# A change to a kernel

A Trainium2 kernel in Tile. Each change is traced through the code before it is run; then its result is given, and at the end why.

## The inputs

From the reference program:

~~~python
D_MODEL = 1024
BATCH = 1
SEQ = 512
DEPTH = 1
CHUNK = 64
Q_BLOCK = 128
N_MEM = 256
HEAD_DIM = 64
A_HEADS = 4
A_QK_DIM = HEAD_DIM
A_V_DIM = 2 * HEAD_DIM
B_HEADS = 8
B_DIM = HEAD_DIM
B_LEFT_CHUNKS = 8
B_BAND = B_LEFT_CHUNKS + 1
REL_CLIP = 128
C_HEADS = 4
C_DIM = 128
D_FF = 2816
ROPE_THETA = 10000.0
EPS = 1e-6
NEG = -1e30
N_BRANCH = 3
A_Q = A_HEADS * 2 * A_QK_DIM
A_V = A_HEADS * A_V_DIM
B_W = B_HEADS * B_DIM
C_W = C_HEADS * C_DIM
BRANCH_W = 512
IN_COLS = 2 * A_Q + A_V + 3 * B_W + C_W
kernel_name = "hybrid_streaming_diff_chunk_mem_layer"
_first_inputs = setup_inputs
_narrow_inputs = setup_inputs
~~~

The reference program's inputs, by name, type and shape:

~~~text
x: float32 [1, 512, 1024]
mem: float32 [1, 256, 1024]
ffn1_norm: float32 [1, 1024]
ffn1_wg: float32 [1, 1024, 2816]
ffn1_wu: float32 [1, 1024, 2816]
ffn1_wd: float32 [1, 2816, 1024]
mix_norm: float32 [1, 1024]
w_in: float32 [1, 1024, 3584]
a_q_norm: float32 [1, 64]
a_k_norm: float32 [1, 64]
a_lambda: float32 [1, 4, 64]
a_sub_norm: float32 [1, 128]
b_q_norm: float32 [1, 64]
b_k_norm: float32 [1, 64]
b_rel_bias: float32 [1, 8, 257]
mem_norm: float32 [1, 1024]
w_mem_kv: float32 [1, 1024, 1024]
c_q_norm: float32 [1, 128]
c_k_norm: float32 [1, 128]
w_gate: float32 [1, 1024, 3072]
b_gate: float32 [1, 3072]
w_branch: float32 [1, 3, 512, 1024]
w_out: float32 [1, 1024, 1024]
ffn2_norm: float32 [1, 1024]
ffn2_wg: float32 [1, 1024, 2816]
ffn2_wu: float32 [1, 1024, 2816]
ffn2_wd: float32 [1, 2816, 1024]
final_norm: float32 [1, 1024]
~~~

## The kernel

This version passes the check below. Parts that the changes do not touch are left out, as marked.

~~~python
import math
from contextlib import ExitStack
import numpy as np
import concourse.bass as bass
import concourse.tile as tile
from concourse import mybir
from concourse.masks import make_identity
from concourse._compat import with_exitstack
F32 = mybir.dt.float32
F32R = mybir.dt.float32r
AF = mybir.ActivationFunctionType
ALU = mybir.AluOpType
AX = mybir.AxisListType
PSUM = bass.MemoryType.PSUM
P = 128
D = 1024
S = 512
NT = S // P
ND = D // P
DFF = 2816
NF = DFF // P
NM = 256
NMT = NM // P
EPS = 1e-6
NEG = -1e30
AHEAD = 600
PLAN_C0 = "p2 c.qt p2 c.sc p2 f4 c.sc2 p3 f2 c.qt f2 c.pt f4 c.pv"
PLAN_C = "c.sc f1 p2 u.ot c.ot p2 u.pt c.sc2 p2 u.qt p3 c.qt f1 u.sc f1 c.pt f1 u.pv f1 c.pv"
PLAN_A = "c.sc p2 c.ot c.sc2 p3 u.pt p2 u.qt u.ot p2 c.pt f2 u.sc f1 u.pv c.pv f3"
PLAN_B = "p5 u.pt p2 u.qt u.ot p2 f1 u.sc f1 u.pv f4"
PLAN_END = "p2 u.ot p1 u.pt p1 u.qt f1 u.sc f1 u.pv"
WARM = 32
CHUNKS = (4, 6, 6, 6)
HS = S // 2
LAMBDA_INIT = 0.8 - 0.6 * math.exp(-0.3 * 0)
C_SCALE = 128 ** -0.5
@with_exitstack
def layer_kernel(ctx: ExitStack, tc: tile.TileContext, a: dict, out: bass.AP):
    nc = tc.nc
    base = ctx.enter_context(tc.tile_pool(name="base", bufs=1))
    pp = ctx.enter_context(tc.tile_pool(name="pp", bufs=1, space=PSUM, reuse_waits="tile"))
    BANKS = {"s": 2, "g": 2, "p": 1, "o": 1, "t": 2}
    def f32(ap):
        return ap.bitcast(F32)
    def bank(tag):
        return pp.tile([P, 512], F32, tag=tag, name="ps_" + tag, bufs=BANKS[tag])
    turn = [0]
    def pair():
        tags = (("s", "s"), ("g", "g"), ("p", "o"))[turn[0] % 3]
        turn[0] += 1
        return [bank(t) for t in tags]
    def buf4k(name):
        return base.tile([P, 1024], F32, tag="raw", name=name, bufs=6)
    def split(raw, hi, lo, engine=None):
        nc.scalar.copy(out=hi, in_=raw)
        (engine or nc.vector).tensor_tensor(out=lo, in0=raw, in1=f32(hi), op=ALU.subtract)
    norm_pool = [None]
    def scratch(name):
        if isinstance(norm_pool[0], list):
            parts = norm_pool[0]
            parts.append(parts.pop(0))
            return parts[-1]
        pool, tag, bufs = norm_pool[0]
        return pool.tile([P, 1024], F32, tag=tag, name=name, bufs=bufs)
    def load(src, n):
        raw = buf4k("wraw")[:, :n]
        dst = raw
        if len(src.shape) == 3:
            dst = raw.rearrange("p (a b) -> p a b", a=src.shape[1])
        nc.sync.dma_start(out=dst, in_=src)
        return raw
    def weight(src, n, pool=None, tags=("whi", "wlo"), bufs=4, raw=None, engine=None):
        if raw is None:
            raw = load(src, n)
        hi, lo = ((pool or base).tile([P, 1024], F32R, tag=t, name=t, bufs=bufs)[:, :n] for t in tags)
        split(raw, hi, lo, engine)
        return hi, lo
    def mm3(ps, st, mv, first, last):
        nc.tensor.matmul(ps, lhsT=st[0], rhs=mv[0], start=first, stop=False)
        nc.tensor.matmul(ps, lhsT=st[0], rhs=mv[1], start=False, stop=False)
        return nc.tensor.matmul(ps, lhsT=st[1], rhs=mv[0], start=False, stop=last)
    def tiny(name, n=8, bufs=4):
        return base.tile([P, 8], F32, tag="y_" + name, name=name, bufs=bufs)[:, :n]
    def rsqrt(ms, who=""):
        n = ms.shape[-1]
        rs = tiny("rs" + who, n)
        nc.gpsimd.tensor_tensor(out=rs, in0=ms, in1=mhalf[:, :n], op=ALU.pow)
        return rs
    def rsqrt_mean(ss, n, inv, who):
        ms = tiny("ms" + who, n)
        nc.vector.tensor_scalar(out=ms, in0=ss, scalar1=inv, scalar2=EPS, op0=ALU.mult, op1=ALU.add)
        return rsqrt(ms, who)
    def load_gain(name):
        g = scratch("gain")
        nc.sync.dma_start(out=g, in_=a[name].partition_broadcast(P))
        return g[:, :512], g[:, 512:]
    def square_half(src, dump, ss):
        nc.scalar.activation(out=dump, in_=src, func=AF.Square, scale=1.0 / 32.0, accum_out=ss)
    def norm_half(xn, src, rs, gain, dh):
        d = slice(dh * 512, dh * 512 + 512)
        nc.vector.scalar_tensor_tensor(out=xn[:, d], in0=src[:, d], scalar=rs, in1=gain[dh],
                                       op0=ALU.mult, op1=ALU.mult)
    def transpose_half(xn, hh, hl, t, dh):
        ps = bank("t")
        for k in range(4):
            c = (dh * 4 + k) * P
            nc.tensor.transpose(ps[:, k * P:(k + 1) * P], xn[:, c:c + P], ident)
        cols = slice(t * P, (t + 1) * P)
        split(ps.rearrange("p (k t) -> p k t", k=4), hh[:, dh * 4:dh * 4 + 4, cols], hl[:, dh * 4:dh * 4 + 4, cols])
    def norm_T(src, ss, gain, h, t):
        ms = tiny("ms", 1)
        nc.vector.tensor_scalar(out=ms, in0=ss[:, 0:1], scalar1=EPS, scalar2=ss[:, 1:2], op0=ALU.add, op1=ALU.add)
        rs = rsqrt(ms)
        xn = scratch("xn")
        for dh in range(2):
            norm_half(xn, src, rs, gain, dh)
            transpose_half(xn, h[0], h[1], t, dh)
    def right_pool(name):
        return tc.tile_pool(name=name, bufs=1, side="right", reuse_waits="tile")
    def new_M(pool):
        mh, ml = (pool.tile([P, 7, 4, HS], F32R, name=n) for n in ("mhi", "mlo"))
        return {i: (mh[:, i - 1], ml[:, i - 1]) for i in range(1, 8)}
    quarters = [0]
    def quarter():
        quarters[0] += 1
        return base.tile([P, 1024], F32, tag=("w4", "kx")[quarters[0] % 2], name="quarter", bufs=2)
    def k4(ap):
        return ap.rearrange("p (k t) -> p k t", k=4)
    class Operands:
        def __init__(self, M, raw):
            self.M, self.raw = M, raw
        def rows(self, src, ss, gain, t):
            ms = tiny("ms", 1)
            nc.vector.tensor_scalar(out=ms, in0=ss[:, 0:1], scalar1=EPS, scalar2=ss[:, 1:2], op0=ALU.add, op1=ALU.add)
            rs = rsqrt(ms)
            xn = scratch("xn")
            for dh in range(2):
                norm_half(xn, src, rs, gain, dh)
                ps = bank("t")
                for k in range(4):
                    c = (dh * 4 + k) * P
                    nc.tensor.transpose(ps[:, k * P:(k + 1) * P], xn[:, c:c + P], ident)
                nc.scalar.copy(out=self.raw[dh][:, :, t * P:(t + 1) * P], in_=k4(ps))
            self.combine(t)
        def combine(self, t):
            M, (r0, r1) = self.M, self.raw
            sub = nc.vector.tensor_tensor
            cols, first = slice(t * P, (t + 1) * P), slice(t % 2 * P, (t % 2 + 1) * P)
            def part(i, raw, c):
                split(raw, M[i][0][:, :, c], M[i][1][:, :, c])
            if t < 2:
                part(1, r0[:, :, cols], cols)
                part(2, r1[:, :, cols], cols)
                return
            if t == 2:
                self.t1, self.t2 = k4(quarter()), k4(quarter())
            t1, t2 = self.t1, self.t2
            sub(out=t1[:, :, first], in0=r0[:, :, cols], in1=r0[:, :, first], op=ALU.subtract)
            sub(out=t2[:, :, first], in0=r1[:, :, cols], in1=t1[:, :, first], op=ALU.subtract)
            part(6, t2[:, :, first], first)
            if t == 3:
                lo, hi = slice(0, HS), slice(HS, S)
                split(t1, *M[5])
                t3, t4 = k4(quarter()), k4(quarter())
                sub(out=t3, in0=r1[:, :, hi], in1=r0[:, :, hi], op=ALU.subtract)
                split(t3, *M[7])
                sub(out=t4, in0=r1[:, :, lo], in1=t2, op=ALU.subtract)
                split(t4, *M[4])
                split(r1[:, :, hi], *M[3])
    def squares(src):
        ss = tiny("ss", 2)
        dump = scratch("sq")
        for dh in range(2):
            d = slice(dh * 512, dh * 512 + 512)
            square_half(src[:, d], dump[:, d], ss[:, dh:dh + 1])
        return ss
    Mp = right_pool("M1")
    M1 = new_M(Mp.__enter__())
    memp = tc.tile_pool(name="memp", bufs=1, reuse_waits="tile")
    norm_pool[0] = (memp.__enter__(), "norm", 3)
    x_dram = nc.dram_tensor("x_mid", (S, D), F32, kind="Internal").ap()
    x_sb = base.tile([P, NT, D], F32, tag="xy", name="x_sb")
    x_v = a["x"].rearrange("(t p) d -> p t d", p=P)
    w1_raw = []
    for t in range(NT):
        nc.sync.dma_start(out=x_sb[:, t, :], in_=x_v[:, t, :])
        if t == 0:
            gain1 = load_gain("ffn1_norm")
        elif t < 3:
            w1_raw.append(load(a["ffn1_w1"][0, t - 1], 1024))
    ident = base.tile([P, P], F32, name="ident")
    make_identity(nc, ident)
    identr = base.tile([P, P], F32R, name="identr")
    nc.vector.tensor_copy(out=identr, in_=ident)
    mhalf = base.tile([P, 8], F32, name="mhalf")
    nc.vector.memset(mhalf, -0.5)
    warm = bank("s")
    for _ in range(WARM):
        nc.tensor.transpose(warm[:, 0:P], ident, ident)
    def add_rows(x_sb, acc, t, dh, scale, after=None, after_half=None, sss={}):
        d = slice(dh * 512, dh * 512 + 512)
        nc.vector.scalar_tensor_tensor(out=x_sb[:, t, d], in0=acc, scalar=scale, in1=x_sb[:, t, d],
                                       op0=ALU.mult, op1=ALU.add)
        if after:
            if dh == 0:
                sss[t] = tiny("sst", 2)
            square_half(x_sb[:, t, d], acc, sss[t][:, dh:dh + 1])
            if dh == 1:
                after(t, sss[t])
            elif after_half:
                after_half(t)
    def add_product(x_sb, stat, nk, w, scale, after, rest_tags):
        chunks = [(k, 2) for k in range(0, nk, 2)]
        ntail = 3
        for dh in range(2):
            d = slice(dh * 512, dh * 512 + 512)
            acc = pair() + pair()
            def chunk(c, *where):
                k0, n = c
                src = w[k0 * P:(k0 + n) * P, d].rearrange("(k p) d -> p k d", p=P)
                return weight(src, n * 512, *where)
            def mms(t, c, wc):
                k0, n = c
                for k in range(n):
                    mm3(acc[t], stat(k0 + k, t), (wc[0][:, k * 512:k * 512 + 512], wc[1][:, k * 512:k * 512 + 512]),
                        k0 + k == 0, k0 + k == nk - 1)
# ... lines 227 to 232 left out
            for t in range(NT):
                for c, wc in rest:
                    mms(t, c, wc)
                add_rows(x_sb, acc[t], t, dh, scale, after)
    class Job:
        def __init__(self, prep, run, blocks=1):
            self.prep, self.run, self.blocks = prep, run, blocks
    def run_jobs(jobs, ring):
        made = alive = 0
        for n, job in enumerate(jobs):
            while made < len(jobs) and (made <= n or alive + jobs[made].blocks <= ring):
                alive += jobs[made].blocks
                jobs[made].got = jobs[made].prep() if jobs[made].prep else None
                made += 1
            with tc.manual_schedule(engines={mybir.EngineType.PE}):
                job.run(job.got)
            alive -= job.blocks
    def ffn(pre, x_sb, M, fp, after, raws=None, before_last=None, after_half=None):
        w1 = a[pre + "_w1"]
        wd = a[pre + "_wd"]
        RING = 6
        spot = [0]
        def block(raw):
            spot[0] += 1
            if spot[0] % RING < 4:
                return weight(None, 1024, raw=raw)
            return weight(None, 1024, fp, ("fhi", "flo"), RING - 4, raw=raw)
        def mm7(ps, blk, m, first):
            for j in range(2):
                c = slice(j * HS, (j + 1) * HS)
                for k in range(4):
                    o = slice((j * 4 + k) * P, (j * 4 + k + 1) * P)
                    st, mv = tuple(w[:, o] for w in blk), tuple(v[:, k, :] for v in M[m])
                    for n, (x, y) in enumerate(((st[0], mv[0]), (st[0], mv[1]), (st[1], mv[0]))):
                        nc.tensor.matmul(ps[:, c], lhsT=x, rhs=y, start=first and j + k + n == 0,
                                         stop=k == 3 and n == 2, skip_group_check=True)
        class Item:
            def __init__(self, ft, G, g0, raws):
                self.ft, self.G, self.g0 = ft, G, g0
                self.raws = list(raws or [])
                self.pr = [None, None]
            def raw(self, i):
                while len(self.raws) <= i:
                    n = len(self.raws)
                    self.raws.append(load(w1[self.ft + n // 2, n % 2], 1024))
                return self.raws[i]
            def prep(self, p):
                add = nc.vector.tensor_tensor
                if p == 1:
                    return block(self.raw(0))
                if p == 2:
                    return block(self.raw(1))
                if p == 6:
                    self.s1, self.s2 = quarter(), quarter()
                    add(out=self.s1, in0=self.raw(2), in1=self.raw(3), op=ALU.add)
                    add(out=self.s2, in0=self.s1, in1=self.raw(0), op=ALU.subtract)
                    return block(self.s2)
                if p == 5:
                    got = block(self.s1)
                    self.s4 = quarter()
                    add(out=self.s4, in0=self.raw(1), in1=self.s2, op=ALU.subtract)
                    return got
                if p == 7:
                    s3 = quarter()
                    add(out=s3, in0=self.raw(0), in1=self.raw(2), op=ALU.subtract)
                    return block(s3)
                if p == 4:
                    return block(self.raw(3))
                return block(self.s4)
            def snap(self):
                v = fp.tile([P, 512], F32, tag="snap", name="snap", bufs=3)
                nc.scalar.copy(out=v, in_=self.y)
                return v
            def plus(self, ps, v):
                c = fp.tile([P, 512], F32, tag="cc", name="cc", bufs=3)
                nc.vector.tensor_tensor(out=c, in0=ps, in1=v, op=ALU.add)
                return c
            def gated(self, c, f, th):
                if self.pr[f] is None:
                    self.pr[f] = fp.tile([P, S], F32, tag="pr", name="pr", bufs=3)
                    self.n = 0
                sg = fp.tile([P, HS], F32, tag="sg", name="sg", bufs=2)
                nc.scalar.activation(out=sg, in_=c[:, :HS], func=AF.Silu)
                pr, cols = self.pr[f], slice(th * HS, (th + 1) * HS)
                nc.vector.tensor_tensor(out=pr[:, cols], in0=sg, in1=c[:, HS:], op=ALU.mult)
            def done(self, f):
                split(self.pr[f], *(v[:, self.g0 + f, :] for v in self.G))
            def run(self, p, blk):
                if p == 1:
                    self.y = bank("s")
                    mm7(self.y, blk, 1, True)
                    self.p1 = self.snap()
                elif p == 2:
                    x = bank("g")
                    mm7(x, blk, 2, True)
                    self.gated(self.plus(x, self.p1), 0, 0)
                elif p == 6:
                    mm7(self.y, blk, 6, False)
                    self.u2 = self.snap()
                elif p == 5:
                    self.z = bank("p" if self.ft // 2 % 2 else "o")
                    mm7(self.z, blk, 5, True)
                elif p == 7:
                    mm7(self.y, blk, 7, False)
                    self.u3 = self.snap()
                    self.gated(self.plus(self.z, self.u3), 1, 1)
                elif p == 4:
                    mm7(self.y, blk, 4, False)
                    self.gated(self.y, 1, 0)
                    self.done(1)
                else:
                    mm7(self.z, blk, 3, False)
                    self.gated(self.plus(self.z, self.u2), 0, 1)
                    self.done(0)
        def product(item, p):
            return Job(lambda: item.prep(p), lambda blk: item.run(p, blk))
        ft = 0
        for n, nf in enumerate(CHUNKS):
            last = n == len(CHUNKS) - 1
            G = [fp.tile([P, 6, S], F32R, tag=t, name=t) for t in ("gh", "gl")]
            items = [Item(ft + i, G, i, raws if ft + i == 0 else None) for i in range(0, nf, 2)]
            w = wd[ft * P:(ft + nf) * P, :]
            order = []
            if ft == 0:
                order += [(items[0], 1), (items[0], 2), (items[1], 1), (items[1], 2)]
            else:
                order += [(items[0], 1), (items[0], 2)]
            for i, item in enumerate(items):
                order += [(item, 6), (item, 5), (item, 7)]
                if i + 1 < len(items) and not (ft == 0 and i == 0):
                    order += [(items[i + 1], 1)]
                if ft == 0 and i == 0:
                    order += [(item, 4), (item, 3)]
                elif i + 1 < len(items):
                    order += [(item, 4), (item, 3), (items[i + 1], 2)]
            jobs = [product(*o) for o in order]
            end = [product(items[-1], 4), product(items[-1], 3)]
            z, other = ("p", "o") if (ft + nf) // 2 % 2 == 0 else ("o", "p")
            for dh in range(2):
                d = slice(dh * 512, dh * 512 + 512)
                acc = []
                def chunk(k, d=d):
                    return weight_block(w[k * P:(k + 2) * P, d].rearrange("(k p) d -> p k d", p=P))
                def weight_block(src):
                    return block(load(src, 1024))
                def mms(t, k0, wc, acc, G=G, nf=nf):
                    for k in range(k0, k0 + 2):
                        o = slice((k - k0) * 512, (k - k0) * 512 + 512)
                        mm3(acc[t], tuple(g[:, k, t * P:(t + 1) * P] for g in G), (wc[0][:, o], wc[1][:, o]),
                            k == 0, k == nf - 1)
                def banks(acc, dh=dh, z=z, other=other):
                    acc.extend(bank(t) for t in (("g", "g", "s", other) if dh == 0 else ("s", z, "g", "g")))
                if dh == 0 or not last:
                    def run(wc, k, acc=acc, mms=mms, banks=banks, nf=nf, dh=dh, last=last):
                        if k == 0:
                            banks(acc)
                        for t in range(NT):
                            mms(t, k, wc, acc)
                            if k == nf - 2:
                                add_rows(x_sb, acc[t], t, dh, 0.5, after if last else None, after_half)
                    for k in range(0, nf, 2):
                        jobs.append(Job(lambda k=k, chunk=chunk: chunk(k), lambda wc, k=k, run=run: run(wc, k)))
                        if dh == 0 and k == 0:
                            jobs += end
                else:
# ... lines 398 to 403 left out
                    for t in range(NT):
                        for i, wc in enumerate(ws):
                            mms(t, 2 * i, wc, acc)
                        add_rows(x_sb, acc[t], t, dh, 0.5, after)
            run_jobs(jobs, RING)
            ft += nf
    def new_G_as_raw(fp):
        return [fp.tile([P, 6, S], F32R, tag=t, name=t).bitcast(F32)[:, 0:4, :] for t in ("gh", "gl")]
    fpool = tc.tile_pool(name="ffn1", bufs=1, reuse_waits="tile")
# ... lines 413 to 417 left out
    def mem_rows():
# ... lines 419 to 421 left out
        mix_in["h"] = tuple(p.tile([P, ND, S], F32R, name=n) for n in ("hh", "hl"))
        mix_in["mTp"] = right_pool("mTp")
        p = mix_in["mTp"].__enter__()
        mix_in["mT"] = [p.tile([P, ND, NM], F32R, name=n) for n in ("mh", "ml")]
        gain = load_gain("mem_norm")
        for t in range(NMT):
            mt = scratch("mt")
            nc.sync.dma_start(out=mt, in_=a["mem"][t * P:(t + 1) * P, :])
            norm_T(mt, squares(mt), gain, mix_in["mT"], t)
    def row_mix(t, ss):
        if t == 0:
            mix_in["g"] = load_gain("mix_norm")
        norm_T(x_sb[:, t, :], ss, mix_in["g"], mix_in["h"], t)
        nc.sync.dma_start(out=x_dram[t * P:(t + 1) * P, :], in_=x_sb[:, t, :])
    ffn("ffn1", x_sb, M1, fp, row_mix, raws=w1_raw, before_last=mem_rows)
    h2, mT = mix_in["h"], mix_in["mT"]
    fpool.__exit__(None, None, None)
    memp.__exit__(None, None, None)
    memp = tc.tile_pool(name="memw", bufs=1, reuse_waits="tile")
    mem_pool = memp.__enter__()
    def heads(ap, n):
        return ap.rearrange("p (h d) -> p h d", h=n)
    def rows_product(acc, actT, w, c0, **where):
        for c in range(4):
            wc = weight(w[c * 256:(c + 1) * 256, c0:c0 + 512].rearrange("(k p) n -> p k n", p=P), 1024, **where)
            for t, ps in enumerate(acc):
                for j in range(2):
                    k, o = 2 * c + j, slice(j * 512, j * 512 + 512)
                    mm3(ps, tuple(m[:, k, t * P:(t + 1) * P] for m in actT), (wc[0][:, o], wc[1][:, o]),
                        k == 0, k == ND - 1)
        return acc
    def head_norm(src, dst, sq):
        nh, hd = src.shape[1], src.shape[2]
        nc.scalar.activation(out=sq, in_=src, func=AF.Square)
        ss = tiny("hss", nh)
        nc.vector.tensor_reduce(out=ss, in_=sq, axis=AX.X, op=ALU.add)
        rs = rsqrt_mean(ss, nh, 1.0 / hd, "h")
        nc.vector.tensor_tensor(out=dst, in0=src, in1=rs.unsqueeze(2).broadcast_to([P, nh, hd]), op=ALU.mult)
    def norm4(ps, yn, sq, gain):
        head_norm(heads(ps, 4), heads(yn, 4), heads(sq, 4))
        v = heads(yn, 4)
        nc.vector.tensor_tensor(out=v, in0=v, in1=gain.unsqueeze(1).broadcast_to([P, 4, 128]), op=ALU.mult)
        return yn
    def heads_T(yn, dst, cols):
        ps = bank("t")
        for h in range(4):
            nc.tensor.transpose(ps[:, h * P:(h + 1) * P], yn[:, h * P:(h + 1) * P], ident)
        split(heads(ps, 4), dst[0][:, :, cols], dst[1][:, :, cols])
    mem_w = dict(pool=mem_pool, tags=("mwh", "mwl"), bufs=2)
    gck, gcq = (mem_pool.tile([P, P], F32, name="gc" + n) for n in "kq")
    for g, n in ((gck, "k"), (gcq, "q")):
        nc.sync.dma_start(out=g, in_=a[f"c_{n}_norm"].partition_broadcast(P))
    mkT = [base.tile([P, 4, NM], F32R, tag="w4", name=n, bufs=2) for n in ("mkh", "mkl")]
    mk_ps = rows_product([bank("s") for _ in range(NMT)], mT, a["w_mem_kv"], 0, **mem_w)
    for t in range(NMT):
        yn = mem_pool.tile([P, 512], F32, tag="mk", name="mk", bufs=3)
        sq = mem_pool.tile([P, 512], F32, tag="mk", name="mksq", bufs=3)
        heads_T(norm4(mk_ps[t], yn, sq, gck), mkT, slice(t * P, (t + 1) * P))
    cq_ps = rows_product([bank(t) for t in ("p", "g", "g", "o")], h2, a["w_in"], 3072)
    y_sb = base.tile([P, ND, S], F32, tag="xy", name="y_sb")
    c_rows = y_sb[:, ND - NT:, :]
    for t in range(NT):
        sq = mem_pool.tile([P, 512], F32, tag="mk", name="cqsq", bufs=3)
        norm4(cq_ps[t], c_rows[:, t, :], sq, gcq)
    lam = mem_pool.tile([P, 512], F32, tag="mk", name="lam", bufs=3)
    la = lam[:, 0:256].rearrange("p (u v d) -> p u v d", u=2, v=2)
    nc.sync.dma_start(out=la, in_=a["a_lambda"].rearrange("(u v) d -> u v d", u=2).partition_broadcast(P))
    lp = heads(lam[:, 256:384], 2)
    nc.vector.tensor_tensor(out=lp, in0=la[:, :, 0, :], in1=la[:, :, 1, :], op=ALU.mult)
    le = base.tile([P, 4], F32, name="le")
    nc.vector.tensor_reduce(out=le[:, 0:2], in_=lp, axis=AX.X, op=ALU.add)
    nc.scalar.activation(out=le[:, 0:2], in_=le[:, 0:2], func=AF.Exp)
    nlam = le[:, 2:3]
    nc.vector.tensor_scalar(out=nlam, in0=le[:, 1:2], scalar1=-LAMBDA_INIT, scalar2=le[:, 0:1],
                            op0=ALU.add, op1=ALU.subtract)
    mv_ps = rows_product([bank("s") for _ in range(NMT)], mT, a["w_mem_kv"], 512, **mem_w)
    mv = base.tile([P, NMT, 512], F32, tag="kx", name="mv", bufs=2)
# ... lines 499 to 503 left out
    mix_o = tc.tile_pool(name="mixo", bufs=1, reuse_waits="tile")
    mo = mix_o.__enter__()
    mix = tc.tile_pool(name="mix", bufs=1, reuse_waits="tile")
    mp = mix.__enter__()
    def bcast(name, src, n):
        g = mp.tile([P, n], F32, name=name)
        nc.sync.dma_start(out=g, in_=src.partition_broadcast(P))
        return g
    gsub = bcast("gsub", a["a_sub_norm"], 128)
    nc.vector.tensor_scalar(out=gsub, in0=gsub, scalar1=1.0 - LAMBDA_INIT, scalar2=None, op0=ALU.mult)
    gb = mp.tile([P, 2, 64], F32, name="gb")
    ga = mp.tile([P, 2, 64], F32, name="ga")
    for g, pre in ((ga, "a"), (gb, "b")):
        nc.sync.dma_start(out=g[:, 0, :], in_=a[pre + "_q_norm"].partition_broadcast(P))
        nc.sync.dma_start(out=g[:, 1, :], in_=a[pre + "_k_norm"].partition_broadcast(P))
        nc.vector.tensor_scalar(out=g[:, 0, :], in0=g[:, 0, :], scalar1=0.125, scalar2=None, op0=ALU.mult)
    cg = mp.tile([P, NT, 2, 64], F32, name="cg")
    sg = mp.tile([P, NT, 2, 64], F32, name="sg")
    rope = a["rope"].rearrange("(t p) c j -> p t c j", p=P)
    for c in range(2):
        nc.sync.dma_start(out=cg[:, :, c, :], in_=rope[:, :, 0, :])
        nc.sync.dma_start(out=sg[:, :, c, :], in_=rope[:, :, 1, :])
        nc.gpsimd.tensor_tensor(out=cg[:, :, c, :], in0=cg[:, :, c, :],
                                in1=ga[:, c, :].unsqueeze(1).broadcast_to([P, NT, 64]), op=ALU.mult)
        for hf in range(2):
            o, i = slice(hf * 32, hf * 32 + 32), slice(32 - hf * 32, 64 - hf * 32)
            nc.gpsimd.tensor_tensor(out=sg[:, :, c, o], in0=sg[:, :, c, o],
                                    in1=ga[:, c, i].unsqueeze(1).broadcast_to([P, NT, 32]), op=ALU.mult)
    hb = mp.tile([P, 24], F32, name="hb")
    with nc.allow_non_contiguous_dma(reason="3072 words, once"):
        nc.sync.dma_start(out=hb, in_=a["b_gate"].rearrange("(n p) -> p n", p=P))
    nc.vector.tensor_scalar(out=hb, in0=hb, scalar1=0.5, scalar2=None, op0=ALU.mult)
    def p_tile(name):
        return mp.tile([P, 512], F32, tag="p", name=name, bufs=4)
    def pT_tile(name):
        return mp.tile([P, 512], F32, tag="pT", name=name, bufs=2)
    def proj_rows(ps, chunks, t, n):
        cols = slice(t * P, (t + 1) * P)
        for k in range(ND):
            w = chunks[k // 2]
            o = slice((k % 2) * n, (k % 2) * n + n)
            mm3(ps[:, :n], (h2[0][:, k, cols], h2[1][:, k, cols]), (w[0][:, o], w[1][:, o]), k == 0, k == ND - 1)
            yield
    def new_oT(name):
        return (mo.tile([P, 4, S], F32R, tag="oh", name=name + "h", bufs=2),
                mo.tile([P, 4, S], F32R, tag="ol", name=name + "l", bufs=2))
    def p_transposed(pt, n):
        ps = bank("t")
        for j in range(n):
            nc.tensor.transpose(ps[:, j * P:(j + 1) * P], pt[:, j * P:(j + 1) * P], ident)
        pT = pT_tile("pT")
        nc.scalar.copy(out=pT[:, :n * P], in_=ps[:, :n * P])
        return pT
    class MemStep:
        def __init__(self, i):
            self.i = i
            self.qs = slice(i * P, (i + 1) * P)
        def qt(self):
            self.cq = [mp.tile([P, 4, P], F32R, tag="gt", name=n, bufs=2) for n in ("cqh", "cql")]
            heads_T(c_rows[:, self.i, :], self.cq, slice(0, P))
        def sc(self):
            self.sum = tiny("csum", 4)
            self.pts = []
            self.scores(0)
        def sc2(self):
            self.scores(1)
        def scores(self, hp):
# ... lines 571 to 576 left out
            nc.vector.tensor_reduce(out=nm, in_=sv, axis=AX.X, op=ALU.max, negate=True)
            nc.vector.tensor_scalar(out=nm, in0=nm, scalar1=C_SCALE, scalar2=None, op0=ALU.mult)
            pt = p_tile("p")
            for j in range(2):
                h = 2 * hp + j
                nc.scalar.activation(out=heads(pt, 2)[:, j, :], in_=sv[:, j, :], func=AF.Exp, scale=C_SCALE,
                                     bias=nm[:, j:j + 1], accum_out=self.sum[:, h:h + 1])
            self.pts.append(pt)
        def pt(self):
            self.pT = [p_transposed(pt, 4) for pt in self.pts]
        def pv(self):
            self.o = bank("s")
            for hp, pT in enumerate(self.pT):
                for j in range(4):
                    h, m = 2 * hp + j // NMT, j % NMT
                    hs = slice(h * P, (h + 1) * P)
                    nc.tensor.matmul(self.o[:, hs], lhsT=pT[:, j * P:(j + 1) * P], rhs=mv[:, m, hs],
                                     start=m == 0, stop=m == NMT - 1)
            nc.vector.reciprocal(out=self.sum, in_=self.sum)
            self.ot_sb = c_rows[:, self.i, :]
            nc.vector.tensor_tensor(out=heads(self.ot_sb, 4), in0=heads(self.o, 4),
                                    in1=self.sum.unsqueeze(2).broadcast_to([P, 4, P]), op=ALU.mult)
        def ot(self):
            ps = bank("t")
            for h in range(4):
                nc.tensor.transpose(ps[:, h * P:(h + 1) * P], self.ot_sb[:, h * P:(h + 1) * P], ident)
            split(heads(ps, 4), oc[0][:, :, self.qs], oc[1][:, :, self.qs])
    class Unit:
        def __init__(self, u):
            self.u, self.isa = u, u < 4
            self.ws = None
        def start(self):
            self.ws = [weight(a["w_u"][self.u, c], 768) for c in range(4)]
            self.qk = mo.tile([P, 4, S], F32R, tag="qk", name="qk", bufs=2)
            self.kx = base.tile([P, 2, S], F32R, tag="kx", name="kx", bufs=2)
            self.v = mp.tile([P, NT, P], F32, tag="vt", name="vt", bufs=2)
            if not self.isa:
                self.wb = base.tile([P, 2, 512], F32, tag="w4", name="wb", bufs=2)
                for c in range(2):
                    nc.sync.dma_start(out=self.wb[:, c, :], in_=a["relb"][(self.u - 4) * 2 + c])
                nc.gpsimd.memset(self.wb[0:64, :, 448:512], NEG)
    class UnitStep:
        def __init__(self, unit, i):
            self.un, self.i = unit, i
            self.qs = slice(i * P, (i + 1) * P)
        def proj(self):
# ... lines 623 to 627 left out
            with tc.high_priority(offset=AHEAD):
                x = heads(ps[:, 0:256], 4)
                sq = mp.tile([P, 4, 64], F32, tag="squ", name="squ", bufs=2)
                nc.scalar.activation(out=sq, in_=x, func=AF.Square)
                nc.scalar.copy(out=un.v[:, t, :], in_=ps[:, 256:384])
                ss = tiny("hss", 4)
                nc.vector.tensor_reduce(out=ss, in_=sq, axis=AX.X, op=ALU.add)
                rs = rsqrt_mean(ss, 4, 1.0 / 64, "h")
                y2 = mp.tile([P, 4, 64], F32, tag="y2", name="y2", bufs=2)
                xq, y2q = (v.rearrange("p (g c) d -> p g c d", g=2) for v in (x, y2))
                def rep(tab):
                    return tab.unsqueeze(2).broadcast_to([P, 2, 2, tab.shape[-1]])
                if un.isa:
                    yb = mp.tile([P, 4, 64], F32, tag="yb", name="yb", bufs=2)
                    ybq = yb.rearrange("p (g c) d -> p g c d", g=2)
                    for hf in range(2):
                        o, i = slice(hf * 32, hf * 32 + 32), slice(32 - hf * 32, 64 - hf * 32)
                        nc.vector.tensor_tensor(out=ybq[:, :, :, o], in0=xq[:, :, :, i], in1=rep(sg[:, t, :, o]),
                                                op=ALU.mult)
                    nc.vector.tensor_tensor(out=y2q, in0=xq, in1=rep(cg[:, t, :, :]), op=ALU.mult)
                    nc.vector.tensor_tensor(out=y2, in0=y2, in1=yb, op=ALU.add)
                else:
                    nc.vector.tensor_tensor(out=y2q, in0=xq, in1=rep(gb), op=ALU.mult)
                nc.vector.tensor_tensor(out=y2, in0=y2, in1=rs.unsqueeze(2).broadcast_to([P, 4, 64]), op=ALU.mult)
                hl = mp.tile([P, 4, 3, 64], F32R, tag="hl3", name="hl3", bufs=2)
                nc.scalar.copy(out=hl[:, :, 0, :], in_=y2)
                nc.vector.tensor_tensor(out=hl[:, :, 1, :], in0=y2, in1=f32(hl[:, :, 0, :]), op=ALU.subtract)
                nc.scalar.copy(out=hl[:, 2:4, 2, :], in_=y2[:, 2:4, :])
            self.hl = hl
        def qt(self):
            un, hl, qs = self.un, self.hl, self.qs
            p1 = bank("t")
            for c in range(4):
                nc.tensor.transpose(p1[:, c * P:(c + 1) * P].bitcast(F32R),
                                    hl[:, c, 0:2, :].rearrange("p a b -> p (a b)"), identr)
            nc.scalar.copy(out=un.qk[:, :, qs], in_=heads(p1, 4))
            p2 = bank("t")
            for c in range(2):
                nc.tensor.transpose(p2[:, c * P:(c + 1) * P].bitcast(F32R),
                                    hl[:, 2 + c, 1:3, :].rearrange("p a b -> p (a b)"), identr)
            nc.vector.tensor_copy(out=un.kx[:, :, qs], in_=heads(p2[:, 0:256], 2))
        def sc(self):
# ... lines 670 to 673 left out
            for c in range(2):
                s_ps = bank("s")
                q = un.qk[:, c, qs]
                for j, k in enumerate((un.qk[:, 2 + c, :nk], un.kx[:, c, :nk])):
                    out_ = s_ps[:, :nk]
                    if i == 0:
                        k, out_ = k.unsqueeze(1).broadcast_to([P, 2, P]), heads(s_ps[:, :256], 2)
                    nc.tensor.matmul(out_, lhsT=q, rhs=k, start=j == 0, stop=j == 1)
                pt = p_tile("p")[:, :nk]
                self.pts.append(pt)
                nm = tiny("nm", 1)
                src = s_ps[:, :nk]
                if un.isa:
                    nc.vector.memset(s_ps[0:64, nk - 64:nk], NEG)
                else:
                    nc.vector.tensor_tensor(out=pt, in0=src, in1=un.wb[:, c, 512 - nk:512], op=ALU.add)
                    src = pt
                nc.vector.tensor_reduce(out=nm, in_=src, axis=AX.X, op=ALU.max, negate=True)
                nc.scalar.activation(out=pt, in_=src, func=AF.Exp, bias=nm, accum_out=self.sum[:, c:c + 1])
            self.rr = tiny("rr", 2)
            nc.vector.reciprocal(out=self.rr, in_=self.sum)
            if un.isa:
                cf = tiny("cf", 1)
                nc.vector.tensor_scalar(out=cf, in0=self.rr[:, 1:2], scalar1=self.sum[:, 0:1], scalar2=nlam,
                                        op0=ALU.mult, op1=ALU.mult)
                p0, p1 = self.pts
                nc.vector.scalar_tensor_tensor(out=p0, in0=p1, scalar=cf, in1=p0, op0=ALU.mult, op1=ALU.add)
                self.pts = [p0]
        def pt(self):
            self.pT = [p_transposed(pt, self.i + 1) for pt in self.pts]
        def pv(self):
            un, i = self.un, self.i
            self.o = o = bank("o")
            for c, pT in enumerate(self.pT):
                vs = slice(0, 128) if un.isa else slice(c * 64, c * 64 + 64)
                for j in range(i + 1):
                    nc.tensor.matmul(o[:, vs], lhsT=pT[:, j * P:(j + 1) * P], rhs=un.v[:, j, vs],
                                     start=j == 0, stop=j == i)
            self.ot_sb = ot = mp.tile([P, P], F32, tag="ot", name="ot", bufs=3)
            o, rr = o[:, 0:P], self.rr
            if un.isa:
                ss = tiny("oss", 1)
                nc.scalar.activation(out=ot, in_=o, func=AF.Square, scale=rr[:, 0:1], accum_out=ss)
                rs = rsqrt_mean(ss, 1, 1.0 / P, "o")
                nc.vector.tensor_tensor(out=rs, in0=rs, in1=rr[:, 0:1], op=ALU.mult)
                nc.vector.scalar_tensor_tensor(out=ot, in0=o, scalar=rs, in1=gsub, op0=ALU.mult, op1=ALU.mult)
            else:
                nc.vector.tensor_tensor(out=heads(ot, 2), in0=heads(o, 2),
                                        in1=rr.unsqueeze(2).broadcast_to([P, 2, 64]), op=ALU.mult)
        def ot(self):
            un = self.un
            ps = self.o[:, P:2 * P]
            nc.tensor.transpose(ps, self.ot_sb, ident)
            split(ps, *(v[:, un.u % 4, self.qs] for v in oTs[un.u // 4]))
    def weight_blocks(src):
        for c in range(src.shape[0]):
            raw = load(src[c], 768)
            hi = mp.tile([P, 768], F32R, tag="fh", name="fh", bufs=2)
            lo = mp.tile([P, 768], F32R, tag="fl", name="fl", bufs=2)
            split(raw, hi, lo)
            for j in range(6):
                yield hi[:, j * P:(j + 1) * P], lo[:, j * P:(j + 1) * P]
    def gate(n, d, ws, dst):
        ps = bank("g")
        for k in range(ND):
            mm3(ps, next(ws), (h2[0][:, k, :], h2[1][:, k, :]), k == 0, k == ND - 1)
            if k == ND - 1:
                nc.scalar.activation(out=dst, in_=ps, func=AF.Tanh, scale=0.5, bias=hb[:, n * ND + d:n * ND + d + 1])
            yield
    def branch(d, ws, oT, g, first, done):
        ps = bank("g")
        for k in range(4):
            mm3(ps, next(ws), tuple(v[:, k, :] for v in oT), k == 0, k == 3)
            if k == 3:
                y = y_sb[:, d, :]
                nc.vector.scalar_tensor_tensor(out=g, in0=g, scalar=1.0, in1=ps, op0=ALU.add, op1=ALU.mult)
                if not first:
                    nc.gpsimd.tensor_tensor(out=y, in0=y, in1=g, op=ALU.add)
                if done:
                    done(d)
            yield
    def gates_first(n):
        ws = weight_blocks(a["w_gf"])
        for d in range(ND):
            yield from gate(n, d, ws, y_sb[:, d, :])
        for d in range(ND):
            yield from branch(d, ws, oc, y_sb[:, d, :], True, None)
    def gate_pieces(n, done=None):
        ws = weight_blocks(a["w_gb"][n])
        for d0 in range(0, ND, 2):
            gts = [mp.tile([P, S], F32, tag="gt", name="gt", bufs=2) for _ in range(2)]
            for j, gt in enumerate(gts):
                yield from gate(n, d0 + j, ws, gt)
            for j, gt in enumerate(gts):
                yield from branch(d0 + j, ws, oTs[n], gt, False, done)
    def advance(gen, n):
        for _ in range(n):
            next(gen, None)
# ... lines 772 to 776 left out
    def due(kind, stage):
        most = 1 if stage == "qt" and kind == "c" else NT
        steps = todo[kind, stage][:most]
        del todo[kind, stage][:most]
        for st in steps:
            with tc.high_priority(offset=AHEAD):
                getattr(st, stage)()
            if stage in nxt[kind]:
                todo[kind, nxt[kind][stage]].append(st)
    def born(kind, step):
        todo[kind, "qt"].append(step)
    def run(step, plan):
        work = {"p": step.proj() if step else fill, "f": fill}
        for item in plan.split():
            if "." in item:
                due(*item.split("."))
            else:
                advance(work[item[0]], int(item[1:]))
        if step:
            born("u", step)
    yT = []
    def y_done(d):
        if d == 0:
            yT.append(new_oT("y"))
        if d == 4:
            yT.append([mo.tile([P, 4, S], F32R, tag="qk", name=n, bufs=2) for n in ("yh", "yl")])
        yh, yl = (v[:, d % 4, :] for v in yT[d // 4])
        nc.scalar.mul(out=yh, in_=y_sb[:, d, :], mul=0.5)
        nc.vector.scalar_tensor_tensor(out=yl, in0=y_sb[:, d, :], scalar=0.5, in1=f32(yh),
                                       op0=ALU.mult, op1=ALU.subtract)
    def fillers():
        yield from gates_first(2)
        yield from gate_pieces(0)
        yield from gate_pieces(1, y_done)
    with tc.manual_schedule(engines={mybir.EngineType.PE}):
# ... lines 812 to 814 left out
        for u in range(8):
            un = Unit(u)
            for i in range(NT):
                if u in (0, 4) and i == 2:
                    oTs.append(new_oT("o" + "ab"[u // 4]))
                run(UnitStep(un, i), (PLAN_C0 if i == 0 else PLAN_C) if u == 0 else PLAN_A if u < 4 else PLAN_B)
        for _ in range(3):
# ... lines 822 to 830 left out
    ops = Operands(M2, [rp.tile([P, 4, S], F32, name=n) for n in ("raw0", "raw1")])
    x_sb = base.tile([P, NT, D], F32, tag="xy", name="x_sb")
# ... lines 833 to 835 left out
    def row_ffn(t, ss):
        if t == 0:
            parts = [mo.tile([P, NT, 512], F32, tag=tag, name="norms", bufs=2) for tag in ("oh", "ol")]
            parts = [v.rearrange("p a b -> p (a b)")[:, o:o + 1024] for v in parts for o in (0, 1024)]
            norm_pool[0] = parts[:1]
            ffn_in["g"] = load_gain("ffn2_norm")
            norm_pool[0] = parts[1:]
        ops.rows(x_sb[:, t, :], ss, ffn_in["g"], t)
# ... lines 844 to 848 left out
    fpool = tc.tile_pool(name="ffn2", bufs=1, reuse_waits="tile")
    fp = fpool.__enter__()
    gf = []
    def row_half(t):
        if t == 0:
            gf.extend(load_gain("final_norm"))
        v = x_sb[:, t, :512]
        nc.gpsimd.tensor_tensor(out=v, in0=v, in1=gf[0], op=ALU.mult)
    def row_out(t, ss):
        ms = tiny("ms", 1)
        nc.vector.tensor_scalar(out=ms, in0=ss[:, 0:1], scalar1=EPS, scalar2=ss[:, 1:2], op0=ALU.add, op1=ALU.add)
        rs = rsqrt(ms)
        xn = scratch("xn")
        nc.scalar.mul(out=xn[:, :512], in_=x_sb[:, t, :512], mul=rs)
        nc.sync.dma_start(out=out[t * P:(t + 1) * P, :512], in_=xn[:, :512])
        norm_half(xn, x_sb[:, t, :], rs, gf, 1)
        nc.scalar.dma_start(out=out[t * P:(t + 1) * P, 512:], in_=xn[:, 512:])
# ... lines 866 to 868 left out
def _rope_table():
    half = 32
    inv = np.float32(10000.0) ** (-np.arange(half, dtype=np.float32) / np.float32(half))
    ang = np.arange(S, dtype=np.float32)[:, None] * inv.astype(np.float32)[None, :]
    c, s = np.cos(ang).astype(np.float32), np.sin(ang).astype(np.float32)
    return np.ascontiguousarray(np.stack([np.concatenate([c, c], 1), np.concatenate([-s, s], 1)], 1))
# ... lines 875 to 899 left out
def kernel(**inputs):
# ... lines 901 to 904 left out
    for name, v in _layout(inputs).items():
        arrays[f"in_{name}"] = v
        aps[name] = nc.dram_tensor(f"in_{name}", v.shape, mybir.dt.from_np(v.dtype), kind="ExternalInput").ap()
    out = nc.dram_tensor("out", (S, D), F32, kind="ExternalOutput").ap()
# ... lines 909 to 913 left out
~~~

## The check

Each version is built for the chip and then run in the instruction-level simulator with its race detector on. The run must end, and the outputs must be finite and agree with the reference within bounds. A version can fail by a data race, a semaphore race, a deadlock, NaN or inf, wrong values, a read of memory that it has not written, or a refusal by the build. The simulator fills memory that was never written with NaN and refuses most reads of bytes that still belong to an earlier tile. Tile gives a tile its slot at its first write; tiles of one tag take their slots in the order in which the code first writes them, while other ready work may be reordered; a deadlock over slots is found when the kernel is built.

## Change 1, to the kernel above

~~~diff
--- before.py
+++ after.py
@@ -144,7 +144,7 @@
             self.combine(t)
         def combine(self, t):
             M, (r0, r1) = self.M, self.raw
-            sub = nc.vector.tensor_tensor
+            sub, neg = nc.vector.tensor_tensor, nc.vector.scalar_tensor_tensor
             cols, first = slice(t * P, (t + 1) * P), slice(t % 2 * P, (t % 2 + 1) * P)
             def part(i, raw, c):
                 split(raw, M[i][0][:, :, c], M[i][1][:, :, c])
@@ -155,8 +155,9 @@
             if t == 2:
                 self.t1, self.t2 = k4(quarter()), k4(quarter())
             t1, t2 = self.t1, self.t2
-            sub(out=t1[:, :, first], in0=r0[:, :, cols], in1=r0[:, :, first], op=ALU.subtract)
-            sub(out=t2[:, :, first], in0=r1[:, :, cols], in1=t1[:, :, first], op=ALU.subtract)
+            sub(out=t1[:, :, first], in0=r0[:, :, first], in1=r0[:, :, cols], op=ALU.subtract)
+            neg(out=t2[:, :, first], in0=r1[:, :, cols], scalar=-1.0, in1=t1[:, :, first], op0=ALU.mult,
+                op1=ALU.subtract)
             part(6, t2[:, :, first], first)
             if t == 3:
                 lo, hi = slice(0, HS), slice(HS, S)
@@ -164,7 +165,7 @@
                 t3, t4 = k4(quarter()), k4(quarter())
                 sub(out=t3, in0=r1[:, :, hi], in1=r0[:, :, hi], op=ALU.subtract)
                 split(t3, *M[7])
-                sub(out=t4, in0=r1[:, :, lo], in1=t2, op=ALU.subtract)
+                neg(out=t4, in0=r1[:, :, lo], scalar=-1.0, in1=t2, op0=ALU.mult, op1=ALU.subtract)
                 split(t4, *M[4])
                 split(r1[:, :, hi], *M[3])
     def squares(src):
@@ -269,36 +270,39 @@
         class Item:
             def __init__(self, ft, G, g0, raws):
                 self.ft, self.G, self.g0 = ft, G, g0
-                self.raws = list(raws or [])
+                self.raws = dict(enumerate(raws or []))
                 self.pr = [None, None]
+            def quadrant(self, i):
+                return w1[self.ft + i // 2, i % 2]
             def raw(self, i):
-                while len(self.raws) <= i:
-                    n = len(self.raws)
-                    self.raws.append(load(w1[self.ft + n // 2, n % 2], 1024))
+                if i not in self.raws:
+                    self.raws[i] = load(self.quadrant(i), 1024)
                 return self.raws[i]
+            def total(self, i, j):
+                v = quarter()
+                nc.sync.dma_start(out=v, in_=self.quadrant(i))
+                nc.gpsimd.dma_start(out=v, in_=self.quadrant(j), accum_op=ALU.add)
+                return v
             def prep(self, p):
-                add = nc.vector.tensor_tensor
                 if p == 1:
+                    self.s1 = self.total(2, 3)
                     return block(self.raw(0))
                 if p == 2:
+                    self.s3 = self.total(2, 0)
                     return block(self.raw(1))
                 if p == 6:
-                    self.s1, self.s2 = quarter(), quarter()
-                    add(out=self.s1, in0=self.raw(2), in1=self.raw(3), op=ALU.add)
-                    add(out=self.s2, in0=self.s1, in1=self.raw(0), op=ALU.subtract)
-                    return block(self.s2)
+                    self.s2 = quarter()
+                    nc.vector.tensor_tensor(out=self.s2, in0=self.s1, in1=self.raw(0), op=ALU.add)
+                    got = block(self.s2)
+                    nc.gpsimd.dma_start(out=self.s2, in_=self.quadrant(1), accum_op=ALU.add)
+                    return got
                 if p == 5:
-                    got = block(self.s1)
-                    self.s4 = quarter()
-                    add(out=self.s4, in0=self.raw(1), in1=self.s2, op=ALU.subtract)
-                    return got
+                    return block(self.s1)
                 if p == 7:
-                    s3 = quarter()
-                    add(out=s3, in0=self.raw(0), in1=self.raw(2), op=ALU.subtract)
-                    return block(s3)
+                    return block(self.s3)
                 if p == 4:
                     return block(self.raw(3))
-                return block(self.s4)
+                return block(self.s2)
             def snap(self):
                 v = fp.tile([P, 512], F32, tag="snap", name="snap", bufs=3)
                 nc.scalar.copy(out=v, in_=self.y)
@@ -307,14 +311,15 @@
                 c = fp.tile([P, 512], F32, tag="cc", name="cc", bufs=3)
                 nc.vector.tensor_tensor(out=c, in0=ps, in1=v, op=ALU.add)
                 return c
-            def gated(self, c, f, th):
+            def gated(self, c, f, th, sign=1.0):
                 if self.pr[f] is None:
                     self.pr[f] = fp.tile([P, S], F32, tag="pr", name="pr", bufs=3)
                     self.n = 0
                 sg = fp.tile([P, HS], F32, tag="sg", name="sg", bufs=2)
-                nc.scalar.activation(out=sg, in_=c[:, :HS], func=AF.Silu)
+                nc.scalar.activation(out=sg, in_=c[:, :HS], func=AF.Silu, scale=sign)
                 pr, cols = self.pr[f], slice(th * HS, (th + 1) * HS)
-                nc.vector.tensor_tensor(out=pr[:, cols], in0=sg, in1=c[:, HS:], op=ALU.mult)
+                nc.vector.scalar_tensor_tensor(out=pr[:, cols], in0=c[:, HS:], scalar=sign, in1=sg, op0=ALU.mult,
+                                               op1=ALU.mult)
             def done(self, f):
                 split(self.pr[f], *(v[:, self.g0 + f, :] for v in self.G))
             def run(self, p, blk):
@@ -335,10 +340,10 @@
                 elif p == 7:
                     mm7(self.y, blk, 7, False)
                     self.u3 = self.snap()
-                    self.gated(self.plus(self.z, self.u3), 1, 1)
+                    self.gated(self.plus(self.z, self.u3), 1, 1, -1.0)
                 elif p == 4:
                     mm7(self.y, blk, 4, False)
-                    self.gated(self.y, 1, 0)
+                    self.gated(self.y, 1, 0, -1.0)
                     self.done(1)
                 else:
                     mm7(self.z, blk, 3, False)
~~~

### Trace

1. Hunks in the diff's order.
 - `combine`: adds the name `neg`; `t1` and `t2` change sign; `t4` changes sign. Touches M[5], M[6], M[4] and quarter tiles, tags "w4" and "kx", 2 slots each.
 - `Item.__init__`, `quadrant`, `raw`: the list becomes a dict over w1 quadrants 0 to 3, tag "raw", 6 slots.
 - `total`: a new quarter tile, one load on sync and one accumulating DMA on gpsimd.
 - `prep`: s1 moves to product 1, s3 to product 2; s2 is an add at product 6 and is then accumulated in place; s4 is gone.
 - `gated`: `sign` scales Silu and the up half.
 - `run`: sign -1.0 for products 7 and 4.

2. Does the algebra still hold? Name the raws R0..R3 and the activations B11 (r0 low), B12 (r0 high), B21 (r1 low), B22 (r1 high). Now t1 = B11-B12. With T = B22-B12+B11, t2 = -B22-t1 = -T. t4 = -B21-t2 = T-B21. M7 = B22-B12 is unchanged. The weights are s1 = R2+R3, s2 = R0+R2+R3, s3 = R2+R0, and the last is R0+R1+R2+R3.
 - After products 1 and 6: u2 = R0·B11-(R0+R2+R3)T = R0(B12-B22)-(R2+R3)T.
 - Adding (R0+R2)(B22-B12) gives u3 = -R2·B11-R3·T.
 - Adding R3(T-B21) gives -(R2·B11+R3·B21). This is `gated(self.y, 1, 0, -1.0)`, the right sign.
 - z = (R2+R3)(B11-B12), so z+u3 = -(R2·B12+R3·B22), also sign -1.0.
 - z + (R0+R1+R2+R3)B22 + u2 = R0·B12+R1·B22, sign +1.
 The four outputs agree. `_layout` is left out but no hunk touches it, and the old formulas fix R0..R3 as the plain quadrants.

3. Does the sign survive `gated`? `scale=sign` with Silu gives silu(-c) = silu(true gate). The vector operation computes (c·sign)·sg. Each operation has at most one PSUM tensor input: `c` is PSUM only for product 4, and `sg` is in SBUF. Product 4 hands `self.y` in directly, as before. Legal and correct.

4. Are the new DMAs legal and ordered? `accum_op=ALU.add` is issued from gpsimd, the engine the Trainium skill's DMA page ties accumulation to. Both sides are F32, so nothing is cast. The destination is SBUF and each element is named once. The accumulate must wait until the plain load has landed, since issue order would not be enough; both write the tile `v`, and Tile tracks write after write and places the semaphore. In product 6, `block(self.s2)` reads s2 before the accumulate is written in code, so that pair is also a tracked dependence. No untracked access here.

5. The dict: `dict(enumerate(raws or []))` holds keys 0 and 1 for the first item. The others load on demand. Product 6 reads `self.raw(0)`, made at product 1. Raw 2 is no longer loaded as a raw; raw 3 is loaded at product 4. Every name is set before its first read: s1 at 1, s3 at 2, s2 at 6, and product 6 follows 1 and 2 in `order`.

6. Do the quarter tiles fit their slots? `tag=("w4", "kx")[quarters[0] % 2], ... bufs=2`: successive calls alternate tags. `ft == 0` orders `(items[0], 1), (items[0], 2), (items[1], 1), (items[1], 2)`, then `(item, 6), (item, 5), (item, 7)`. Preps run in job order. In ffn1 the calls are:
 - call 1, kx: s1 of item 0
 - call 2, w4: s3 of item 0
 - call 3, kx: s1 of item 1
 - call 4, w4: s3 of item 1
 - call 5, kx: s2 of item 0
 Calls 1, 3 and 5 share a tag whatever the starting parity. The first-write order within kx is s1(0), s1(1), s2(0), with two slots.

7. Can one of the first two be released before s2(0) is written? The first write of s2(0) is `tensor_tensor(out=self.s2, in0=self.s1, in1=self.raw(0), op=ALU.add)`, and it reads s1(0). The release of s1(0) therefore needs that add to finish, and the add needs a slot. s1(0) cannot supply it. Moving the split of product 5 earlier does not help, because the add itself remains a reader.

8. Can s1(1) supply the slot? Its readers are the add of item 1's product 6 and the split of item 1's product 5. Number the blocks by `spot[0]`: item 0 p1=1, p2=2, item 1 p1=3, p2=4, item 0 p6=5, p5=6, p7=7, p4=8, p3=9, item 1 p6=10, p5=11. `spot[0] % RING < 4` sends 4, 5, 10 and 11 to "fhi"/"flo", which have 2 slots. Block 10 takes block 4's slot, and block 11 needs block 5's. Block 5 is `block(self.s2)` of item 0, which waits for s2(0) itself. So the split that reads s1(1) stands behind s2(0), and the cycle closes through the second slot too. PE order gives the same answer: it runs item 0's product 6 before the jobs that free these blocks.

9. Was the old order free of this? Old item 0 took s1 and s2 at product 6, s4 at product 5 and s3 at product 7; products 1 and 2 took none. s1 and s2 lay in different tags, and at s2's write nothing else of item 1 was held. Moving s1 and s3 forward to products 1 and 2 removed that.

10. Later chunks, briefly: item i+1's product 1 comes after item i's 6, 5 and 7, so s1 of the next item is written after s2(i). The trouble is specific to the `ft == 0` prologue, which always runs, first in ffn1. The left-out lines of `mem_rows` and `add_product` do not bear on it: another user of the two tags could only hold slots, never add any.

11. Weighing. The algebra, signs, accumulating DMAs and operand rules close. The slot cycle of steps 6 to 8 holds on every schedule: the third kx tile's first writer reads the first kx tile, and the second is held behind it. It is met while the kernel is being built, before any value or race can be observed. The forecast is a deadlock over the quarter slots.

Verdict before the run: it deadlocks (chance of passing: 4 in 100).

### Result

The version deadlocked.

~~~text
DeadlockException: Deadlock detected!
Tile quarter_283 (needed by I-284, InstTensorTensor from kernel.py::295) is waiting for a slot of tag 'kx' of pool 'base' (bufs=2); all of that tag's slots are held by quarter_251, quarter_265.
Tile quarter_936 (needed by I-937, InstDMACopy from kernel.py::283) is waiting for a slot of tag 'w4' of pool 'base' (bufs=2); all of that tag's slots are held by quarter_274, quarter_436.
Tile wraw_930 (needed by I-931, InstDMACopy from kernel.py::70) is waiting for a slot of tag 'raw' of pool 'base' (bufs=6); all of that tag's slots are held by wraw_543, wraw_581, wraw_654, wraw_688, wraw_729, wraw_74.
Tile ps_t_3911 (needed by I-3912, InstMatmult from kernel.py::107) is waiting for a slot of tag 't' of pool 'pp' (bufs=2); all of that tag's slots are held by ps_t_3884, ps_t_3892.
If the tiles on a line above must be live at the same time, raise bufs= for their tag or give some of them another tag.
  line 914, in kernel: with tile.TileContext(nc, schedule_with_timeline_sim=True) as tc:
~~~

## Trying a fix

Steps 6 to 8 found this: `quarter_283` is s2 of item 0, and `quarter_251` and `quarter_265` are the two s1 tiles. Taking s3 early at product 2 puts all three on "kx". Taking s3 at product 7 lets s2(0) share with s1(0) only.

~~~diff
--- before.py
+++ after.py
@@ -289,5 +289,4 @@
                     return block(self.raw(0))
                 if p == 2:
-                    self.s3 = self.total(2, 0)
                     return block(self.raw(1))
                 if p == 6:
@@ -300,5 +299,5 @@
                     return block(self.s1)
                 if p == 7:
-                    return block(self.s3)
+                    return block(self.total(2, 0))
                 if p == 4:
                     return block(self.raw(3))
~~~

The first calls become s1(0), s1(1), s2(0), s3(0), s2(1), s3(1), on alternating tags. Each call finds a slot whose earlier readers precede it in the code; afterwards s2, s3 and the next s1 recur with the same property. Block order and weights stay. The remaining risk is a fault in the accumulating DMAs, or likely an unseen user of "w4" or "kx", hidden so far because the build stopped. Chance of passing: 84 in 100.

The patched version passed the check.

The run confirms that the slot deadlock is gone and that no second fault shows in the check; the patched version was not run on a chip. The patch cures the fault for the check: the sums s1 are still taken at product 1, and s2(0) meets only s1(0) on its tag. It gives up the early start of s3's loads at product 2, one part of the change. No other printed place calls for the same repair.

## Why change 1 failed

The check's slot rule decides the case: a tile takes its slot at its first write, and that writer cannot wait for the release of a tile that it must itself read. With two slots, the other holder must then be free of readers that depend on the new tile. Before change 1, products 1 and 2 took no quarter tile, which protected the prologue.

On a chip. The build stops while the instructions are being ordered, so no program exists and nothing reaches a chip.

The trace in hindsight. The forecast was right and the cause real. Steps 6 to 8 decided it: call 5 lands in kx, its writer reads s1 of item 0, and s1 of item 1 waits behind block 5.

One sentence of step 8 is false: PE "runs item 0's product 6 before the jobs that free these blocks". Block 4 is freed by `(items[1], 2)`, fourth in the order, ahead of item 0's product 6, fifth. The cycle does not need it; block 5 suffices.

The algebra of step 2 recomputes correctly. The pass of the patched version, which keeps them, supports the signs and the accumulating DMAs in the simulator. No step decisive for the verdict rested on left-out lines.

To carry over. When a change makes temporaries earlier in a software-pipelined order, list the first writes per tag through the prologue. Check, for each tile beyond `bufs`, that at least one slot holder is not read by the tile's first writer and has no other use that waits for that tile.
